# A change to a kernel

A Trainium2 kernel in Tile for eight cores. Each change is traced through the code before it is run; then its result is given, and at the end why.

## The inputs

From the reference program:

~~~python
D_MODEL = 1024
BATCH = 1
SEQ = 2048
DEPTH = 2
CHUNK = 64
N_EVEN = (DEPTH + 1) // 2
N_ODD = DEPTH // 2
A_WIDTH = D_MODEL // 2
A_HEAD_DIM = 128
A_HEADS = A_WIDTH // A_HEAD_DIM
A_SUB = 8
A_NSUB = CHUNK // A_SUB
B_WIDTH = D_MODEL // 2
B_HEAD_DIM = 64
B_HEADS = B_WIDTH // B_HEAD_DIM
B_DECAY_LORA = 64
B_ICL_LORA = 64
B_VRES_LORA = 32
C_WIDTH = D_MODEL
C_BLOCKS = 4
C_BLOCK_DIM = C_WIDTH // C_BLOCKS
C_CONV = 4
C_POW = 8.0
EVEN_SPLITS = (A_WIDTH, 2 * A_WIDTH, 3 * A_WIDTH, 4 * A_WIDTH, 4 * A_WIDTH + B_WIDTH, 4 * A_WIDTH + 2 * B_WIDTH, 4 * A_WIDTH + 3 * B_WIDTH, 4 * A_WIDTH + 4 * B_WIDTH)
EVEN_COLS = 4 * A_WIDTH + 5 * B_WIDTH
ODD_COLS = 2 * C_WIDTH
DEEPNORM_ALPHA = (2.0 * DEPTH) ** 0.25
DEEPNORM_BETA = (8.0 * DEPTH) ** -0.25
LN_EPS = 1e-5
RMS_EPS = 1e-6
B_GN_EPS = B_HEAD_DIM * 1e-5
kernel_name = 'hybrid_hgrn2_rwkv7_rglru_deepnorm_encoder'
_first_inputs = setup_float32
_narrow_inputs = setup_float32
~~~

The reference program's inputs, by name, type and shape, before any split over the cores:

~~~text
x: bfloat16 [1, 2048, 1024]
c: bfloat16 [1, 1024]
ada_w: bfloat16 [2, 1024, 3072]
ada_b: bfloat16 [2, 3072]
ln_g: bfloat16 [2, 1024]
ln_b: bfloat16 [2, 1024]
ev_w_in: bfloat16 [1, 1024, 4608]
ev_w_out: bfloat16 [1, 1024, 1024]
a_lb_logits: bfloat16 [1, 512]
a_norm_g: bfloat16 [1, 512]
b_mu: bfloat16 [1, 5, 512]
b_w0: bfloat16 [1, 512]
b_w1: bfloat16 [1, 512, 64]
b_w2: bfloat16 [1, 64, 512]
b_a0: bfloat16 [1, 512]
b_a1: bfloat16 [1, 512, 64]
b_a2: bfloat16 [1, 64, 512]
b_kk: bfloat16 [1, 512]
b_ka: bfloat16 [1, 512]
b_rk: bfloat16 [1, 8, 64]
b_gn_g: bfloat16 [1, 512]
b_gn_b: bfloat16 [1, 512]
b_vmu: bfloat16 [0, 512]
b_v0: bfloat16 [0, 512]
b_v1: bfloat16 [0, 512, 32]
b_v2: bfloat16 [0, 32, 512]
od_w_in: bfloat16 [1, 1024, 2048]
od_conv_w: bfloat16 [1, 4, 1024]
od_conv_b: bfloat16 [1, 1024]
od_wa: bfloat16 [1, 4, 256, 256]
od_ba: bfloat16 [1, 4, 256]
od_wx: bfloat16 [1, 4, 256, 256]
od_bx: bfloat16 [1, 4, 256]
od_lam: bfloat16 [1, 1024]
od_w_out: bfloat16 [1, 1024, 1024]
~~~

## The kernel

This version passes the check below. Parts that the changes do not touch are left out, as marked.

~~~python
import ml_dtypes
import numpy as np
import concourse.bass as bass
from concourse import mybir
from concourse.libnrt import PhysicalAddress, get_dma_mask_from_physical
from concourse.replica_groups import logical_to_physical_core_id
ACT = mybir.ActivationFunctionType
ALU = mybir.AluOpType
AX = mybir.AxisListType
BF = mybir.dt.bfloat16
F32 = mybir.dt.float32
U16 = mybir.dt.uint16
GROUPS = [list(range(8))]
SQRT2 = 2.0 ** 0.5
EXPM05 = float(np.exp(-0.5))
LEVELS_A = (1, 2, 4, 8, 16)
LEVELS_B = (1, 2, 4, 8, 16, 32, 64)
def input_shard_spec():
    ax = ("core_a", "core_b", "hbm")
    r = {"ada_w": (None, None, ax), "ada_b": (None, ax), "b_rk": (None, ax, None), "b_w2": (None, None, ax), "b_a2": (None, None, ax)}
    for nm in ("b_w0", "b_a0", "b_kk", "b_ka", "b_gn_g", "b_gn_b"):
        r[nm] = (None, ax)
    return r
def _constants():
# ... lines 25 to 28 left out
    incl = (p <= f).astype(np.float32)
# ... lines 30 to 44 left out
    cf = np.concatenate([eye, np.tile((np.arange(8) % 2)[None, :], (128, 1))], 1).astype(np.float32)
    return c16.astype(ml_dtypes.bfloat16), cu, cf
def kernel(tc, ins, outs):
    nc = tc.nc
    V, S, G, T = nc.vector, nc.scalar, nc.gpsimd, nc.tensor
# ... lines 50 to 52 left out
    c16n, cun, cfn = _constants()
    def tt(out, a, b, op=ALU.mult, e=None):
        (e or V).tensor_tensor(out=out, in0=a, in1=b, op=op)
    def ts(out, a, s1, s2=None, op0=ALU.mult, op1=ALU.add, e=None):
        if s2 is None:
            (e or V).tensor_scalar(out=out, in0=a, scalar1=s1, scalar2=None, op0=op0)
        else:
            (e or V).tensor_scalar(out=out, in0=a, scalar1=s1, scalar2=s2, op0=op0, op1=op1)
    def stt(out, a, s, b, op0=ALU.mult, op1=ALU.add):
        V.scalar_tensor_tensor(out=out, in0=a, scalar=s, in1=b, op0=op0, op1=op1)
    def act(out, a, f, bias=None, scale=None):
        kw = {}
        if bias is not None:
            kw["bias"] = bias
        if scale is not None:
            kw["scale"] = scale
        S.activation(out=out, in_=a, func=f, **kw)
    from contextlib import ExitStack
    with ExitStack() as es:
        sp = es.enter_context(tc.sbuf_pool(name="sp", bufs=1))
        CLS = [(2064, 13), (4224, 10), (8192, 4), (16384, 4)]
        CLSA = [(2048, 8), (4608, 2)]
        SHARED = ("GT", "hp", "wl", "gAt0", "gAt1", "yc", "yn", "CAH", "cxa", "tr", "sin")
        class Pool:
            def __init__(self, cls, pre):
                self.cls, self.pre = cls, pre
            def tile(self, shape, dt, name=None, tag=None):
                n = 4 if dt == F32 else 2
                for d in shape[1:]:
                    n *= d
                if name in SHARED:
                    flat = sp.tile([128, 512], BF, name=name, tag="c1024", bufs=6)
                    v = flat[0:shape[0], 0:n // 2]
                    v = v.bitcast(dt) if dt != BF else v
                    nm = "abcdef"[:len(shape) - 1]
                    return v.rearrange("p (" + " ".join(nm) + ") -> p " + " ".join(nm), **{a: d for a, d in zip(nm, shape[1:])}) if len(shape) > 2 else v
                if n <= 1024:
                    return sp.tile(list(shape), dt, name=name, **({"tag": tag} if tag else {}))
                for sz, bufs in self.cls:
                    if n <= sz:
                        flat = sp.tile([128, sz // 2], BF, name=name, tag=f"{self.pre}{sz}", bufs=bufs)
                        v = flat[0:shape[0], 0:n // 2]
                        if dt != BF:
                            v = v.bitcast(dt)
                        if len(shape) > 2:
                            nm = "abcdef"[:len(shape) - 1]
                            v = v.rearrange("p (" + " ".join(nm) + ") -> p " + " ".join(nm), **{a: d for a, d in zip(nm, shape[1:])})
                        return v
                raise ValueError((name, n))
        cp = sb = Pool(CLS, "c")
        ap_ = Pool(CLSA, "a")
        pz = es.enter_context(tc.psum_pool(name="pz", bufs=6))
        pa = es.enter_context(tc.psum_pool(name="pa", bufs=2))
        def sml(dt=F32, shape=(128, 512)):
            return pz.tile(list(shape), dt, name="sml", tag="sml")
        def smlA(dt=F32, shape=(128, 512)):
            return pa.tile(list(shape), dt, name="smlA", tag="smlA")
        def big(shape=(128, 512), f=None):
            return [(f or sml)(shape=shape) for _ in range(2)]
        def sa_(shape, dt=BF, name="t"):
            return ap_.tile(list(shape), dt, name=name)
        def st(shape, dt=BF, name="t"):
            return sb.tile(list(shape), dt, name=name)
        ld_ = nc.sync.dma_start
        la_ = nc.scalar.dma_start
        cT = cp.tile([128, 8], BF, name="cT")
        SM1 = cp.tile([14, 128], BF, name="SM1")
        cI = cp.tile([128, 128], BF, name="cI")
        ada = cp.tile([128, 2, 8, 384], BF, name="ada")
        xo = cp.tile([128, 2, 1024], BF, name="xo")
        VR = cp.tile([8, 2, 64], BF, name="VR")
# ... lines 124 to 133 left out
        wB = cp.tile([128, 8, 4, 64], BF, name="wB")
        wl = cp.tile([128, 4, 2, 64], BF, name="wl")
        wz = cp.tile([128, 8, 512], BF, name="wz")
        lo2 = cp.tile([128, 64], BF, name="lo2")
        c16 = cp.tile([128, c16n.shape[1] - 128], BF, name="c16")
        cf = cp.tile([128, cfn.shape[1]], F32, name="cf")
        cu = cp.tile([128, cun.shape[1]], U16, name="cu")
# ... lines 141 to 150 left out
        def loads_after_mod0(mo):
            V.tensor_copy(out=wB[0:1, 0, 0, 0:1], in_=mo[0:1, 0:1])
            with tc.manual_schedule(engines={mybir.EngineType.SP}):
                for q in range(4):
                    ld_(out=wB[:, :, q, :], in_=evB[q][:, :, bass.ds(pid * 64, 64)])
        ident = cI[:]
# ... lines 157 to 160 left out
        mA = [cu[:, 32 * i:32 * i + 32] for i in range(6)]
        mB = [cu[:, 192 + 128 * i:192 + 128 * i + 128] for i in range(7)]
        identf = cf[:, 0:128]
        epsc = cp.tile([128, 3], F32, name="epsc")
# ... lines 165 to 167 left out
        def sqrt_warm(after):
            w = cp.tile([1, 2], F32, name="warm")
            ts(w[:, 0:1], after, 0.0, 1.0)
            act(w[:, 1:2], w[:, 0:1], ACT.Sqrt)
        psm = sml(BF, (128, 16))
        T.transpose(psm[:, 0:14], SM1[:], ident[0:14, 0:14])
        sm1 = cp.tile([128, 14], BF, name="sm1")
        V.tensor_copy(out=sm1[:], in_=psm[:, 0:14])
        adab = sm1[:, 0:6].rearrange("p (l g) -> p l g", l=2)
        muz = sm1[:, 6:14].rearrange("p (q m) -> p q m", q=2)
        cth = cp.tile([128, 8], F32, name="cth")
        cond = cp.tile([128, 8], BF, name="cond")
# ... lines 180 to 184 left out
        def mod_send(l):
# ... lines 186 to 189 left out
            mo = cp.tile([128, 4], F32, name=f"mo{l}")
# ... lines 191 to 194 left out
            me = cp.tile([128, 8, 4], F32, name=f"me{l}")
# ... lines 196 to 200 left out
        def mod_recv(l):
            md = cp.tile([128, 24], F32, name=f"md{l}")
            V.tensor_copy(out=md[:].rearrange("p (r i) -> p r i", i=3), in_=mes[l][:, :, 0:3])
            ts(md[:, 8:24], md[:, 8:24], 1.0, op0=ALU.add)
            mods[l] = md
            return md
        mod_send(0)
        md = mod_recv(0)
        hTo = cp.tile([128, 8, 2, 128], BF, name="hTo")
# ... lines 210 to 221 left out
        HH = [cp.tile([128, 2, 8, 2, 2, 128], BF, name=f"H{q}") for q in range(2)]
        H = [HH[q // 2][:, q % 2] for q in range(4)]
        hall = cp.tile([128, 8, 2, 2, 128], BF, name="hall")
        hp = st([128, 2, 2, 128], name="hp")
        wA = cp.tile([128, 8, 4, 128], BF, name="wA")
        gnb = cp.tile([128, 2, 64], BF, name="gnb")
        ang = cp.tile([128, 128], BF, name="ang")
        SM2 = cp.tile([80, 128], BF, name="SM2")
        wo = [None, None]
        lnr = cp.tile([128, 2, 2, 1024], BF, name="lnr")
        V.tensor_copy(out=lo2[0:1, 0:1], in_=hTo[0:1, 7, 0, 0:1])
        with tc.manual_schedule(engines={mybir.EngineType.SP}):
            ld_(out=lo2[0:64, :], in_=ins["b_w2"][0])
            ld_(out=lo2[64:128, :], in_=ins["b_a2"][0])
            ld_(out=c16[:], in_=nc.inline_tensor(np.ascontiguousarray(c16n[:, 128:]), name="c16d")[:])
        PEQ = {mybir.EngineType.PE}
        ORD = tc.manual_schedule(engines={mybir.EngineType.PE, mybir.EngineType.Activation, mybir.EngineType.DVE})
        rst = cp.tile([128, 8, 128], BF, name="rst")
        G.memset(rst[:], 1.0)
        G.memset(rst[:, :, 0:1], 0.0)
        U = [st([128, 1032], name=f"U{q}") for q in range(3)]
        for q in range(3):
            G.memset(U[q][0:64, 0:1], 0.0)
        ORD.__enter__()
        with tc.collective(replica_groups=GROUPS, shared_outs=[h[:] for h in H] + [hall[:]], sems=5) as cc:
            incs = []
            for q in range(4):
                incs.append(cc.remote_dma_broadcast_einops(
                    H[q][:].rearrange("p r k c t -> p r (k c t)"), hTo[:, 2 * q:2 * q + 2].rearrange("p k c t -> p (k c t)"),
                    remote_sem=cc.sems[q], repeat="R p f -> S p R f"))
            wl1 = cp.tile([128, 2, 4, 2, 64], BF, name="wl1")
# ... lines 253 to 280 left out
        vf = cp.tile([128, 8], F32, name="vf")
        V.tensor_copy(out=vf[:], in_=psv[:])
        V.tensor_copy(out=wA[0:1, 0, 0, 0:1], in_=hp[0:1, 0, 0, 0:1])
        with tc.manual_schedule(engines={mybir.EngineType.SP}):
# ... lines 285 to 295 left out
            for i, nm in enumerate(("b_gn_g", "b_gn_b")):
                ld_(out=gnb[:, i, :], in_=ins[nm][0].unsqueeze(0).broadcast_to([128, 64]))
            ld_(out=ang[:], in_=ins["a_norm_g"][0][bass.ds(head * 128, 128)].unsqueeze(0).broadcast_to([128, 128]))
            for l in range(2):
                for i, nm in enumerate(("ln_g", "ln_b")):
                    ld_(out=lnr[:, l, i, :], in_=ins[nm][l].unsqueeze(0).broadcast_to([128, 1024]))
        om = cp.tile([128, 3], F32, name="om")
        ts(om[:], vf[:, 0:3], -1.0, 1.0)
        nkk = cp.tile([128, 1], F32, name="nkk")
        ts(nkk[:], vf[:, 5:6], -1.0)
        half = cp.tile([128, 4], F32, name="half")
        ts(half[:, 0:2], vf[:, 3:5], 0.5)
        ts(half[:, 2:3], vf[:, 6:7], 0.5)
        ts(half[:, 3:4], vf[:, 6:7], -0.5, 1.0)
        P = [[[sml() for n in range(2)] for c in range(2)], [[(sml, smlA)[c]() for n in range(2)] for c in range(2)]]
        def bpass(pr_, ks):
            for k in ks:
                for c in range(2):
                    for n in range(2):
                        T.matmul(P[pr_][c][n][:], lhsT=wB[:, k, 2 * pr_:2 * pr_ + 2, :].rearrange("p q n -> p (q n)"),
                                 rhs=H[k // 2][:, 4 * n:4 * n + 4, k % 2, c, :], start=(k == 0), stop=(k == 7))
        bpass(0, range(8))
        bpass(1, range(6))
        graw = st([128, 1024], name="graw")
        def evac(q, c, n, e):
            pr_, lo = {1: (0, 0), 2: (0, 64), 0: (1, 0), 3: (1, 64)}[q]
            src = P[pr_][c][n][lo:lo + 64, :]
            dst = graw[64 * c:64 * c + 64, 512 * n:512 * n + 512] if q == 3 else U[q][64 * c:64 * c + 64, 1 + 512 * n:513 + 512 * n]
            if e is S:
                act(dst, src, ACT.Copy)
            else:
                e.tensor_copy(out=dst, in_=src)
        def halo_(q):
            V.tensor_copy(out=U[q][64:128, 0:1], in_=U[q][0:64, 1024:1025])
        for n in range(2):
# ... lines 331 to 339 left out
        for c in range(2):
# ... lines 341 to 346 left out
            act(hidf[0:64, 1024 * c:1024 * c + 1024], hidf[0:64, 1024 * c:1024 * c + 1024], ACT.Tanh)
        halo_(1)
        rkv = [st([128, 1024], name=f"lp{q}") for q in range(3)]
        def lerp(q):
            tmp = st([128, 1024], name="lerp_t")
            ts(tmp[:], U[q][:, 0:1024], vf[:, q:q + 1])
            stt(rkv[q][:], U[q][:, 1:1025], om[:, q:q + 1], tmp[:])
        rB, kB, vB = rkv
        lerp(1)
        kkn = st([128, 1024], name="kkn")
        ts(kkn[:], kB[:], nkk[:])
        k2 = st([128, 1024], name="k2")
        tt(k2[:], kkn[:], kkn[:])
        tha = st([128, 1024], F32, name="tha")
        ld = st([128, 1024], F32, name="ld")
        for q, (dst, hc) in enumerate(((ld, 0), (tha, 1))):
            pl = big()
            for n in range(2):
# ... lines 365 to 367 left out
            for n in range(2):
                act(dst[:, 512 * n:512 * n + 512], pl[n][:], ACT.Tanh, scale=0.5, bias=half[:, hc:hc + 1])
        bpass(1, (6, 7))
        pn = big()
# ... lines 372 to 376 left out
        qh = sa_([128, 8, 128], name="qh")
        q0 = sa_([128, 8, 128], name="q0")
        khA = sa_([128, 8, 128], name="khA")
        fA = sa_([128, 1024], F32, name="fA")
        q0f = q0[:].rearrange("p r t -> p (r t)")
        khf = khA[:].rearrange("p r t -> p (r t)")
        qhf = qh[:].rearrange("p r t -> p (r t)")
        def qf_mm(qi):
            pps = []
            for n in range(2):
                pp = sml()
                for k in range(8):
                    T.matmul(pp[:], lhsT=wA[:, k, qi, :], rhs=H[k // 2][:, 4 * n:4 * n + 4, k % 2, bass.ds(par, 1), :].rearrange("p r c t -> p r (c t)"),
                             start=(k == 0), stop=(k == 7))
                pps.append(pp)
            return pps
        pq_ = qf_mm(0)
        ts(ld[:], ld[:], -0.5 * EXPM05, -0.5 * EXPM05)
        Bc = st([128, 8, 128], F32, name="Bc")
        Bcf = Bc[:].rearrange("p j t -> p (j t)")
        V.tensor_tensor_scan(out=Bcf, data0=rst[:].rearrange("p j t -> p (j t)"), data1=ld[:], initial=0.0, op0=ALU.mult, op1=ALU.add)
        cm = cp.tile([128, 8], F32, name="cm")
        V.tensor_copy(out=cm[:], in_=Bc[:, :, 63])
        gs_ = cp.tile([128, 8], F32, name="gs_")
        tt(Bc[:], Bc[:], cm[:].unsqueeze(2).broadcast_to([128, 8, 128]), ALU.subtract)
        S.preload_act_table_set("natural_log_exp_and_others")
        act(rs[:], rs[:], ACT.Ln)
        rsb = st([128, 1024], name="rsb")
        act(rsb[:], rs[:], ACT.Exp, scale=-0.5)
        E1 = st([128, 1024], name="E1")
        E2 = st([128, 1024], name="E2")
        ecn = cp.tile([128, 8], F32, name="ecn")
        ec0 = cp.tile([128, 1], F32, name="ec0")
        act(ecn[:], cm[:], ACT.Exp, scale=-1.0)
        act(E1[:], Bcf, ACT.Exp)
        act(E2[:], Bcf, ACT.Exp, scale=-1.0)
        halo_(2)
        lerp(2)
        for n in range(2):
            evac(0, 0, n, V)
        for n in range(2):
            act(q0f[:, 512 * n:512 * n + 512], pq_[n][:], ACT.Copy)
        pf_ = qf_mm(1)
        for n in range(2):
            evac(0, 1, n, S)
        for c in range(2):
            for n in range(2):
                evac(3, c, n, S)
        iA = sa_([128, 8, 128], name="iA")
        gA = sa_([128, 8, 128], name="gA")
        def ig_mm(rh):
            pi = sml(shape=(128, 2, 2, 128))
            for r in range(2):
                for k in range(8):
                    T.matmul(pi[:, r].rearrange("p q n -> p (q n)"), lhsT=H[k // 2][:, 2 * rh + r, k % 2, bass.ds(par, 1), :].rearrange("p c t -> p (c t)"),
                             rhs=wA[:, k, 2:4, :].rearrange("p q n -> p (q n)"), start=(k == 0), stop=(k == 7))
            rl = slice(2 * rh, 2 * rh + 2)
            act(iA[:, rl], pi[:, :, 0, :], ACT.Copy)
            act(gA[:, rl], pi[:, :, 1, :], ACT.Copy)
        nicl = st([128, 1024], name="nicl")
        ts(nicl[:], tha[:], -0.5, -0.5)
        AR = st([128, 8, 2, 128], name="AR")
        Bt = st([128, 8, 128], name="Bt")
        Kt = st([128, 8, 128], name="Kt")
        def jt(t):
            return t[:].rearrange("p (j t) -> p j t", j=8)
        tt(kkn[:], kkn[:], rsb[:])
        tt(nicl[:], nicl[:], kkn[:])
        tt(AR[:, :, 0, 0], jt(kkn)[:, :, 0], ecn[:])
        tt(AR[:, :, 0, 1:128], jt(kkn)[:, :, 1:128], jt(E1)[:, :, 0:127])
        tt(Bt[:], jt(nicl), jt(E2))
        SC = st([128, 2, 8, 4, 128], name="SC")
        SCf = SC[:].rearrange("p c j q t -> p (c j) q t")
        strict, incl = mask4[:, 0:1, :].broadcast_to([128, 4, 128]), mask4[:, 1:2, :].broadcast_to([128, 4, 128])
        def score_mm(ty, g):
            ps = sml(shape=(128, 4, 128))
            for i in range(4):
                j, pr = 4 * (g % 2) + i, slice(64 * (g // 2), 64 * (g // 2) + 64)
                T.matmul(ps[:, i, :], lhsT=(Bt, Kt)[ty // 2][pr, j, :], rhs=AR[pr, j, ty % 2, :], start=True, stop=True)
            return ps
        def score(ty, gs=range(4)):
            for g in gs:
                gl = slice(4 * g, 4 * g + 4)
                ps = score_mm(ty, g)
                act(SCf[:, gl, ty, :], ps[:], ACT.Copy)
                tt(SCf[:, gl, ty, :], SCf[:, gl, ty, :], incl if ty % 2 else strict, e=G)
        def halves(t, m, odd):
            return t.rearrange("p (b two m) -> p b two m", two=2, m=m)[:, :, odd, :]
        def halves4(t, m, odd):
            return t.rearrange("p g (b two m) -> p g b two m", two=2, m=m)[:, :, :, odd, :]
        idb = ident.unsqueeze(1).broadcast_to([128, 16, 128])
        Y = st([128, 16, 128], name="Y")
        Q = st([128, 16, 128], name="Q")
        G.tensor_copy(out=Y[:], in_=idb)
        G.memset(Q[:], 0.0)
        X = st([128, 16, 128], name="X")
        pns = [score_mm(0, g) for g in range(4)]
        for g in range(4):
            gl = slice(4 * g, 4 * g + 4)
            tt(SCf[:, gl, 0, :], pns[g][:], strict)
            V.copy_predicated(out=halves4(Y[:, gl], 1, 1), mask=halves(mB[0], 1, 1).unsqueeze(1).broadcast_to([128, 4, 64, 1]), data=halves4(SCf[:, gl, 0, :], 1, 1))
            px = sml(BF, (128, 4, 128))
            for i in range(4):
                T.transpose(px[:, i, :], Y[:, 4 * g + i, :], ident)
            act(X[:, gl], px[:], ACT.Copy)
        kfac = st([128, 1024], name="kfac")
        kh = st([128, 1024], name="kh")
        def k_side():
            halo_(0)
            lerp(0)
            ts(kfac[:], tha[:], half[:, 2:3], half[:, 3:4])
            tt(kh[:], kB[:], kfac[:])
            tt(Kt[:], jt(kh), jt(E2))
            tt(AR[:, :, 1, :], jt(rB), jt(E1))
            V.tensor_copy(out=gs_[:], in_=Bc[:, :, 127])
            tt(gs_[:, 0:7], gs_[:, 0:7], cm[:, 1:8], ALU.add)
            act(gs_[:], gs_[:], ACT.Exp)
            act(ec0[:], cm[:, 0:1], ACT.Exp)
        bon = st([128, 1024], name="bon")
        RW = st([128, 2, 8, 2, 64], name="RW")
        TBK = st([128, 8, 2, 2, 64], name="TBK")
        bs = cp.tile([128, 8, 2], F32, name="bs")
        VG = st([128, 8, 2, 2, 64], name="VG")
        gvt = st([128, 8, 2, 64], name="gvt")
        gAt = sa_([128, 8, 128], name="gAt")
        def vg_major(n):
            pt = sml(BF, (128, 4, 2, 128))
            for j in range(4):
                tl = slice(128 * (4 * n + j), 128 * (4 * n + j) + 128)
                T.transpose(pt[:, j, 0, :], vB[:, tl], ident)
                T.transpose(pt[:, j, 1, :], graw[:, tl], ident)
            act(VG[:, 4 * n:4 * n + 4].rearrange("p j q c n -> p j q (c n)"), pt[:], ACT.Copy)
        def token_major(j4s):
            for j4 in j4s:
                pt = sml(BF, (128, 2, 3, 128))
                for jj in range(2):
                    j = 2 * j4 + jj
                    T.transpose(pt[:, jj, 0, :], AR[:, j, 0, :], ident)
                    T.transpose(pt[:, jj, 1, :], Bt[:, j, :], ident)
                    T.transpose(pt[:, jj, 2, :], Kt[:, j, :], ident)
                V.tensor_copy(out=RW[:, :, 2 * j4:2 * j4 + 2, 0, :], in_=pt[:, :, 0, :].rearrange("p j (c n) -> p c j n", c=2))
                act(TBK[:, 2 * j4:2 * j4 + 2].rearrange("p j q c n -> p j q (c n)"), pt[:, :, 1:3, :], ACT.Copy)
        def bonus():
            stt(bon[:], rB[:], vf[:, 7:8], kh[:], op0=ALU.mult, op1=ALU.mult)
            pbn = sml(shape=(128, 8, 2))
            for j in range(8):
                T.matmul(pbn[:, j, :], lhsT=bon[:, 128 * j:128 * j + 128], rhs=bd2, start=True, stop=True)
            V.tensor_copy(out=bs[:], in_=pbn[:])
        DGb = ap_.tile([128, 8, 32], BF, name="DGb")
        G.memset(DGb[:], 0.0)
        PT = sa_([128, 8, 128], name="PT")
        G.memset(PT[:], 0.0)
        lst = {"D": fA[:], "poff": None}
        def a_prep():
            for n in range(2):
                act(fA[:, 512 * n:512 * n + 512], pf_[n][:], ACT.Tanh, scale=0.5)
            ts(khf, fA[:], -0.5, 0.5, e=G)
            ts(fA[:], fA[:], 0.5, 0.5, e=G)
            tt(qhf, q0f, fA[:], e=G)
        def dscore(kk_, qq_):
            pd = smlA(shape=(128, 8, 32))
            for r in range(8):
                for b in range(4):
                    T.matmul(pd[32 * b:32 * b + 32, r, :], lhsT=kk_[:, r, 32 * b:32 * b + 32], rhs=qq_[:, r, 32 * b:32 * b + 32], start=True, stop=True)
            return pd
        def dpred(pd, mask):
            V.copy_predicated(out=DGb[:], mask=mask.unsqueeze(1).broadcast_to([128, 8, 32]), data=pd[:])
        def a_level(li):
            m = (1, 2, 4, 8, 16, 32, 64)[li]
            D = lst["D"]
            nb = 1024 // (2 * m)
            if m <= 16:
                lst["pd"] = (dscore(khA, qh), mA[li + 1])
            else:
                if lst["poff"] is None:
                    lst["poff"] = big((128, 4, 128), smlA)
                poff = lst["poff"]
                for r in range(8):
                    for b in range(128 // (2 * m)):
                        o = 2 * m * b
                        T.matmul(poff[r // 4][o:o + m, r % 4, o + m:o + 2 * m], lhsT=khA[:, r, o:o + m], rhs=qh[:, r, o + m:o + 2 * m], start=True, stop=True)
            Dv = D.rearrange("p (n two) -> p n two", two=2)
            q4 = qhf.rearrange("p (n two m) -> p n two m", two=2, m=m)
            k4 = khf.rearrange("p (n two m) -> p n two m", two=2, m=m)
            tt(q4[:, :, 1, :], q4[:, :, 1, :], Dv[:, :, 0:1].broadcast_to([128, nb, m]), e=G)
            tt(k4[:, :, 0, :], k4[:, :, 0, :], Dv[:, :, 1:2].broadcast_to([128, nb, m]), e=G)
            Dn = ap_.tile([128, nb], F32, name=f"Dn{m}")
            tt(Dn[:], Dv[:, :, 0], Dv[:, :, 1], e=G)
            lst["D"] = Dn[:]
        def mv_():
            for c in range(2):
                pv = sml(shape=(128, 8, 64))
                for j in range(8):
                    T.matmul(pv[:, j, :], lhsT=SC[:, c, j, 2, :], rhs=VG[:, j, 0, c, :], start=True, stop=True)
                act(RW[:, c, :, 1, :], pv[:], ACT.Copy)
        cvf = cp.tile([128, 10, 8], F32, name="cvf")
        hb = cp.tile([128, 2, 8], F32, name="hb")
        sp4 = cp.tile([128, 8], F32, name="sp4")
        sa = cp.tile([128, 8], F32, name="sa")
        nsp4 = cp.tile([128, 8], F32, name="nsp4")
        def vec1():
            psc = sml(BF, (128, 80))
            T.transpose(psc[:], SM2[:], ident[0:80, 0:80])
            V.tensor_copy(out=cvf[:].rearrange("p a b -> p (a b)"), in_=psc[:])
            ts(hb[:], cvf[:, 5:7, :], 0.5)
            ts(sa[:], cvf[:, 7, :], -1.0)
            tt(sa[:], sa[:], cvf[:, 7, :], ALU.min)
            act(sa[:], sa[:], ACT.Exp)
            act(sa[:], sa[:], ACT.Ln, bias=1.0)
            ts(sp4[:], cvf[:, 7, :], -1.0, 0.0, op1=ALU.max)
            tt(sp4[:], sp4[:], sa[:], ALU.add)
            ts(nsp4[:], sp4[:], -4.0)
            ts(sp4[:], sp4[:], 4.0)
        def gate_tanh():
            act(gvt[:], VG[:, :, 1].rearrange("p j c n -> p j (c n)").rearrange("p j (c n) -> p j c n", c=2), ACT.Tanh, scale=0.5)
            act(gAt[:], gA[:], ACT.Tanh, scale=0.5)
        GBt = [None, None]
        def gbt(l):
            gb = big()
            for k in range(8):
                T.matmul(gb[k // 4][:, 128 * (k % 4):128 * (k % 4) + 128], lhsT=mods[l][:, 16 + k:17 + k].broadcast_to([128, 128]), rhs=identf, start=True, stop=True)
            GBt[l] = st([128, 1024], name=f"GBt{l}")
            for n in range(2):
                act(GBt[l][:, 512 * n:512 * n + 512], gb[n][:], ACT.Copy, scale=0.5 / SQRT2)
        P1 = st([128, 2, 8, 64], name="P1")
        P2 = st([128, 2, 8, 64], name="P2")
        def gnw(i):
            return gnb[:, i, :].unsqueeze(1).unsqueeze(1).broadcast_to([128, 2, 8, 64])
        def gn_prep():
            gv = VG[:, :, 1].rearrange("p j c n -> p c j n")
            gt_ = gvt[:].rearrange("p j c n -> p c j n")
            tt(gvt[:], gvt[:], VG[:, :, 1], e=G)
            tt(gvt[:], gvt[:], VG[:, :, 1], ALU.add, e=G)
            tt(P1[:], gnw(0), gt_, e=G)
            tt(P2[:], VG[:, :, 0].rearrange("p j c n -> p c j n"), bs[:].rearrange("p j c -> p c j").unsqueeze(3).broadcast_to([128, 2, 8, 64]), e=G)
            tt(P2[:], P2[:], gnw(1), ALU.add, e=G)
            tt(P2[:], P2[:], gt_, e=G)
        def diag0():
            lst["pd"] = (dscore(khA, q0), mA[0])
        def apred():
            dpred(*lst["pd"])
        def L(f, *a):
            return lambda: f(*a)
        def wo0_load():
            wo[0] = cp.tile([128, 8, 1024], BF, name="wo0")
            ld_(out=wo[0][:], in_=ins["ev_w_out"][0].rearrange("(k p) n -> p k n", p=128))
        MID = {
            1: [L(mod_send, 1), wo0_load, L(ig_mm, 0), L(vg_major, 0)],
            2: [L(token_major, (0, 1)), L(vg_major, 1), L(ig_mm, 1), L(diag0)],
            3: [L(score, 2, (0, 1)), L(token_major, (2, 3)), L(a_level, 0)],
            4: [L(score, 2, (2, 3)), L(score, 1, (0, 1)), L(a_level, 1), L(ig_mm, 2)],
            5: [L(score, 1, (2, 3)), L(mv_), L(a_level, 2), L(ig_mm, 3), L(vec1)],
            6: [L(score, 3), L(a_level, 3), L(gate_tanh), L(gbt, 0)],
        }
        END = {
            1: [L(k_side), L(a_prep)],
            2: [L(apred)],
            3: [L(apred)],
            4: [L(apred), L(bonus), L(mod_recv, 1)],
            5: [L(apred)],
            6: [L(apred)],
        }
        for lv in range(1, 7):
            m = LEVELS_B[lv]
            for g in range(4):
                gl = slice(4 * g, 4 * g + 4)
                pq = sml(shape=(128, 4, 64 // m, m))
                for i in range(4):
                    T.matmul(pq[:, i], lhsT=SCf[:, 4 * g + i, 0, :], rhs=halves(X[:, 4 * g + i, :], m, 0), start=True, stop=True)
                if g == 3:
                    V.tensor_copy(out=halves4(Q[:, gl], m, 0), in_=pq[:])
                else:
                    act(halves4(Q[:, gl], m, 0), pq[:], ACT.Copy)
            for f in MID[lv]:
                f()
            for g in range(4):
                gl = slice(4 * g, 4 * g + 4)
                py = sml(shape=(128, 4, 64 // m, m))
                for i in range(4):
                    T.matmul(py[:, i], lhsT=Q[:, 4 * g + i, :], rhs=halves(Y[:, 4 * g + i, :], m, 1), start=True, stop=True)
                V.copy_predicated(out=halves4(Y[:, gl], m, 1), mask=halves(mB[lv], m, 1).unsqueeze(1).broadcast_to([128, 4, 64 // m, m]), data=py[:])
            if lv < 6:
                m2 = 2 * m
                for g in range(4):
                    gl = slice(4 * g, 4 * g + 4)
                    px = sml(shape=(128, 4, 64 // m2, m2))
                    for i in range(4):
                        T.matmul(px[:, i], lhsT=Y[:, 4 * g + i, :], rhs=halves(ident, m2, 0), start=True, stop=True)
                    if g >= 2:
                        V.tensor_copy(out=halves4(X[:, gl], m2, 0), in_=px[:])
                    else:
                        act(halves4(X[:, gl], m2, 0), px[:], ACT.Copy)
            for f in END[lv]:
                f()
        def wo_scale(l):
            for k in range(8):
                tt(wo[l][:, k, :], wo[l][:, k, :], GBt[l][:], e=G)
        gn_prep()
        tt(gAt[:], gAt[:], gA[:], e=G)
        tt(gA[:], gAt[:], gA[:], ALU.add, e=G)
        tt(gA[:], gA[:], ang[:].unsqueeze(1).broadcast_to([128, 8, 128]), e=G)
        wo_scale(0)
        WZ = st([128, 16, 2, 64], name="WZ")
        RWf = RW[:].rearrange("p c j q n -> p (c j) (q n)")
        for g in range(4):
            pw = sml(shape=(128, 4, 128))
            for i in range(4):
                T.matmul(pw[:, i, :], lhsT=Y[:, 4 * g + i, :], rhs=RWf[:, 4 * g + i, :], start=True, stop=True)
            act(WZ[:, 4 * g:4 * g + 4].rearrange("p j q n -> p j (q n)"), pw[:], ACT.Copy)
        a_level(4)
        apred()
        a_level(5)
        a_level(6)
        D, poff = lst["D"], lst["poff"]
        GT = st([128, 8, 64], name="GT")
        GH = st([128, 8, 64], F32, name="GH")
        pg = sml(shape=(128, 8, 64))
        for j in range(8):
            for c in range(2):
                T.matmul(pg[64 * c:64 * c + 64, j, :], lhsT=WZ[:, 8 * c + j, 0, :], rhs=TBK[:, j, 0, c, :], start=True, stop=True)
        tt(GT[:], pg[:], eye64.unsqueeze(1).broadcast_to([128, 8, 64]), ALU.add)
        ph = sml(shape=(128, 8, 64))
        for j in range(8):
            for c in range(2):
                T.matmul(ph[64 * c:64 * c + 64, j, :], lhsT=TBK[:, j, 0, c, :], rhs=WZ[:, 8 * c + j, 1, :], start=True, stop=False)
                T.matmul(ph[64 * c:64 * c + 64, j, :], lhsT=TBK[:, j, 1, c, :], rhs=VG[:, j, 0, c, :], start=False, stop=True)
        tt(GH[:], ph[:], gs_[:].unsqueeze(2).broadcast_to([128, 8, 64]))
        Rh = st([128, 8, 128], name="Rh")
        for jh in range(2):
# ... lines 706 to 708 left out
                    jj = 4 * jh + j
                    T.matmul(pr_[64 * c:64 * c + 64, j, :], lhsT=WZ[:, 8 * c + jj, 0, :], rhs=SC[:, c, jj, 1, :], start=True, stop=True)
            tt(Rh[:, 4 * jh:4 * jh + 4, :], pr_[:], AR[:, 4 * jh:4 * jh + 4, 1, :], ALU.add)
        for h in range(2):
            rl = slice(4 * h, 4 * h + 4)
            act(PT[0:64, rl, 64:128], poff[h][0:64, :, 64:128], ACT.Copy)
            act(PT[0:32, rl, 32:64], poff[h][0:32, :, 32:64], ACT.Copy)
            act(PT[64:96, rl, 96:128], poff[h][64:96, :, 96:128], ACT.Copy)
        KT = sa_([128, 8, 128], name="KT")
        pk = sml(BF, (128, 8, 128))
        for r in range(8):
            T.transpose(pk[:, r, :], khA[:, r, :], ident)
        act(KT[:], pk[:], ACT.Copy)
        pds = big((128, 4, 128), smlA)
        for r in range(8):
            T.matmul(pds[r // 4][:, r % 4, :], lhsT=KT[:, r, :], rhs=iA[:, r, :], start=True, stop=True)
        SL = sa_([128, 9, 128], F32, name="SL")
        G.memset(SL[:, 0, :], 0.0)
        cD = cp.tile([128, 9], F32, name="cD")
        flag = cp.tile([128, 1], F32, name="flag")
        V.tensor_copy(out=flag[:], in_=cf[:, bass.ds(pid + 128, 1)])
        V.tensor_copy(out=cD[:, 0:1], in_=flag[:])
# ... lines 731 to 734 left out
        def sl_step(r):
            stt(SL[:, r + 1, :], SL[:, r, :], D[:, r:r + 1], pds[r // 4][:, r % 4, :])
        def sl_end():
            V.tensor_copy(out=sfin[:], in_=SL[:, 8, :])
        def cd_step(r):
            tt(cD[:, r + 1:r + 2], cD[:, r:r + 1], D[:, r:r + 1])
        def pt_diag(b):
            bl = slice(32 * b, 32 * b + 32)
            V.tensor_copy(out=PT[bl, :, bl], in_=DGb[bl])
        def st_step(r):
            stt(STt[:, r, :], sin[:], cD[:, r:r + 1], SL[:, r, :])
        def sin_():
            V.tensor_copy(out=sin[:], in_=sall[:, bass.ds(head * 2, 1), :].rearrange("p r n -> p (r n)"))
# ... lines 748 to 750 left out
        SBb = cp.tile([128, 8, 2, 64], BF, name="SBb")
        SBa = cp.tile([128, 8, 128], BF, name="SBa")
        pys = [None, None]
        def gn_ops(c):
            py = pys[c]
            Ysq = st([128, 8, 64], F32, name="Ysq")
            s1 = cp.tile([128, 8], F32, name=f"s1{c}")
            s2 = cp.tile([128, 8], F32, name=f"s2{c}")
            m2 = cp.tile([128, 8], F32, name=f"m2{c}")
            yc = sb.tile([128, 8, 64], BF, name="yc", tag="yc")
            yn = sb.tile([128, 8, 64], BF, name="yn", tag="yn")
            def bc(t):
                return t[:].unsqueeze(2).broadcast_to([128, 8, 64])
# ... lines 764 to 773 left out
        FILL = {0: [[lambda r=r: sl_step(r)] for r in range(8)], 1: []}
# ... lines 775 to 819 left out
        os_ = cp.tile([128, 8], F32, name="os_")
        V.tensor_reduce(out=os_[:], in_=osq[:], axis=AX.X, op=ALU.add)
# ... lines 822 to 824 left out
        V.reciprocal(out=os_[:], in_=os_[:])
        on = sa_([128, 8, 128], name="on")
# ... lines 827 to 830 left out
        RCa = cp.tile([128, 8, 128], BF, name="RCa")
        RCb = cp.tile([128, 2, 8, 64], BF, name="RCb")
# ... lines 833 to 839 left out
        DW = st([128, 8, 4, 128], name="DW")
        for m in range(8):
            for kk in range(4):
                act(DW[:, m, kk, :], ident, ACT.Copy, scale=cvf[:, kk, m:m + 1])
        w1 = []
        for i in range(2):
            w = cp.tile([128, 8, 1024], BF, name=f"w1{i}")
            nc.sync.dma_start(out=w[:], in_=ins["od_w_in"][0].rearrange("(k p) n -> p k n", p=128)[:, :, 1024 * i:1024 * i + 1024])
            w1.append(w)
        wo[1] = cp.tile([128, 8, 1024], BF, name="wo1")
        nc.sync.dma_start(out=wo[1][:], in_=ins["od_w_out"][0].rearrange("(k p) n -> p k n", p=128))
        wg = cp.tile([128, 2, 8, 256], BF, name="wg")
        for i, nm in enumerate(("od_wa", "od_wx")):
            nc.sync.dma_start(out=wg[:, i], in_=ins[nm][0].rearrange("g (m p) n -> p (g m) n", p=128))
        wo_scale(1)
        def outproj(mix, xin, l, korder, each=None):
            py = [big() for _ in range(2)]
            for c in range(2):
                for n in range(2):
                    T.matmul(py[c][n][:], lhsT=ident, rhs=xin[:, c, 512 * n:512 * n + 512], start=True, stop=False)
            for k in korder:
                if each is not None:
                    each(k)
                for c in range(2):
                    for n in range(2):
                        T.matmul(py[c][n][:], lhsT=mix(k, c), rhs=wo[l][:, k, 512 * n:512 * n + 512], start=False, stop=(k == korder[-1]))
            return py
        def lnorm(py, l, xn, done=None):
            st6 = sb.tile([128, 2, 2, 6], F32, name="st6", tag="st6")
            mv = sb.tile([128, 2, 3], F32, name="mv", tag="mv")
# ... lines 870 to 896 left out
        a1 = cp.tile([128, 2, 8], F32, name="a1")
# ... lines 898 to 913 left out
        V.tensor_copy(out=tail[:], in_=h1[:, :, :, 128:131])
# ... lines 915 to 918 left out
        HL = st([128, 17, 8, 3], name="HL")
# ... lines 920 to 928 left out
        XC = st([128, 8, 2, 132], name="XC")
# ... lines 930 to 938 left out
        ssum = cp.tile([128, 8, 2], F32, name="ssum")
        def proj(m0):
            pt = sml(shape=(128, 2, 256))
            for mm in range(2):
                m = m0 + mm
                for k in range(8):
                    T.matmul(pt[:, mm, :], lhsT=w1[m // 8][:, k, 128 * (m % 8):128 * (m % 8) + 128], rhs=h1[:, k, :, 3:131], start=(k == 0), stop=(k == 7))
            return pt
        def xproj(g):
            pt = proj(2 * g)
            act(XC[:, 2 * g:2 * g + 2, :, 3:131], pt[:].rearrange("p m (c t) -> p m c t", c=2), ACT.Copy)
        def halo():
            ph = smlA(shape=(128, 8, 2, 3))
            for m in range(8):
                for k in range(8):
                    T.matmul(ph[:, m], lhsT=w1[0][:, k, 128 * m:128 * m + 128], rhs=h1[:, k, :, 0:3], start=(k == 0), stop=(k == 7))
            V.tensor_copy(out=XC[:, :, :, 0:3], in_=ph[:])
# ... lines 956 to 980 left out
        def gproj(g):
            pt = proj(8 + 2 * g)
            ml = slice(2 * g, 2 * g + 2)
            act(g1t[:, ml], pt[:], ACT.Tanh, scale=0.5)
            stt(sg[:, ml], g1t[:, ml], 1.0, pt[:], op0=ALU.add, op1=ALU.mult)
        with tc.manual_schedule(engines=PEQ):
# ... lines 987 to 1001 left out
        as_ = cp.tile([128, 8, 2], F32, name="as_")
        V.tensor_copy(out=as_[:], in_=a4[:, :, :, 0])
        V.memset(a4[:, :, :, 0], 0.0)
        h4 = hs[:].rearrange("p m (c t) -> p m c t", c=2)
        def scan(g):
            gl = slice(2 * g, 2 * g + 2)
            V.tensor_tensor_scan(out=hs[:, gl].rearrange("p m t -> p (m t)"), data0=av[:, gl].rearrange("p m t -> p (m t)"),
                                 data1=Tt[:, gl].rearrange("p m t -> p (m t)"), initial=0.0, op0=ALU.mult, op1=ALU.add)
# ... lines 1010 to 1016 left out
        cxo = cp.tile([128, 8, 2, 2], F32, name="cxo")
# ... lines 1018 to 1020 left out
        V.tensor_copy(out=cxo[:, :, :, 1], in_=h4[:, :, :, 127])
        cxa = cp.tile([128, 8, 32], F32, name="cxa")
# ... lines 1023 to 1026 left out
        CAH = cp.tile([128, 2, 8, 2, 8], F32, name="CAH")
# ... lines 1028 to 1031 left out
        PHs = cp.tile([128, 8, 17], F32, name="PHs")
        V.memset(PHs[:, :, 0:1], 0.0)
        PHo = cp.tile([128, 8, 16], F32, name="PHo")
        V.tensor_tensor_scan(out=PHo[:].rearrange("p m s -> p (m s)"), data0=CAH[:, 0].rearrange("p m c r -> p (m c r)"),
                             data1=CAH[:, 1].rearrange("p m c r -> p (m c r)"), initial=0.0, op0=ALU.mult, op1=ALU.add)
        V.tensor_copy(out=PHs[:, :, 1:17], in_=PHo[:])
        hin = cp.tile([128, 8, 2], F32, name="hin")
# ... lines 1039 to 1044 left out
        def gated(k):
            if k % 2 == 0:
                g, gl = k // 2, slice(k, k + 2)
                scan(g)
                tt(mix1[:, gl].rearrange("p m c t -> p m (c t)"), hs[:, gl], sg[:, gl])
        xn1 = st([128, 2, 1024], name="xn1")
        py1 = outproj(lambda k, c: mix1[:, k, c, :], x1, 1, range(8), gated)
        OA = [cp.tile([128, 7, 1024], BF, name=f"OA{c}") for c in range(2)]
        od = outs[0][0].rearrange("(c r p) d -> p c r d", c=2, p=128)
        def done(c):
            tt(xn1[:, c, :], xn1[:, c, :], lnr[:, 1, 0, :])
            tt(xn1[:, c, :], xn1[:, c, :], lnr[:, 1, 1, :], ALU.add)
        lnorm(py1, 1, xn1, done)
        SRC = ((1, 2, 3), (4, 5), (6, 7))
# ... lines 1059 to 1080 left out
~~~

## The check

Each version is built for the chip and then run in the instruction-level simulator with its race detector on. The run must end, and the outputs must be finite and agree with the reference within bounds. A version can fail by a data race, a semaphore race, a deadlock, NaN or inf, wrong values, a read of memory that it has not written, or a refusal by the build. The simulator fills memory that was never written with NaN and refuses most reads of bytes that still belong to an earlier tile. Tile gives a tile its slot at its first write; tiles of one tag take their slots in the order in which the code first writes them, while other ready work may be reordered; a deadlock over slots is found when the kernel is built. The race detector takes semaphore waits and drains, with what follows from them, as order. Queue order serves between TensorE's matmuls and transposes, except in the row-tile case below; on another engine it does not order a compute instruction's write after an earlier compute instruction's read, whatever the distance. It also counts as data races, when nothing orders them, two engines on one PSUM bank and 32-partition quadrant, reads included; two matmuls from different row tiles of one tiling mode into one bank and quadrant; and two Pool instructions in which different Q7 cores both read or both write the same 16 partitions, the cores being counted from each operand's start partition. A wait on an engine's compute instruction covers its earlier compute instructions. Most reads of SBUF or PSUM bytes last written under another tensor's name are refused, padding included.

## Change 1, to the kernel above

~~~diff
--- before.py
+++ after.py
@@ -235,7 +235,7 @@
             ld_(out=lo2[64:128, :], in_=ins["b_a2"][0])
             ld_(out=c16[:], in_=nc.inline_tensor(np.ascontiguousarray(c16n[:, 128:]), name="c16d")[:])
         PEQ = {mybir.EngineType.PE}
-        ORD = tc.manual_schedule(engines={mybir.EngineType.PE, mybir.EngineType.Activation, mybir.EngineType.DVE})
+        ORD = tc.manual_schedule(engines={mybir.EngineType.PE, mybir.EngineType.Activation, mybir.EngineType.DVE, mybir.EngineType.Pool})
         rst = cp.tile([128, 8, 128], BF, name="rst")
         G.memset(rst[:], 1.0)
         G.memset(rst[:, :, 0:1], 0.0)
@@ -307,6 +307,15 @@
         ts(half[:, 0:2], vf[:, 3:5], 0.5)
         ts(half[:, 2:3], vf[:, 6:7], 0.5)
         ts(half[:, 3:4], vf[:, 6:7], -0.5, 1.0)
+        idb = ident.unsqueeze(1).broadcast_to([128, 16, 128])
+        Y = st([128, 16, 128], name="Y")
+        Q = st([128, 16, 128], name="Q")
+        G.tensor_copy(out=Y[:], in_=idb)
+        G.memset(Q[:], 0.0)
+        DGb = ap_.tile([128, 8, 32], BF, name="DGb")
+        PT = sa_([128, 8, 128], name="PT")
+        G.memset(DGb[:], 0.0)
+        G.memset(PT[:], 0.0)
         P = [[[sml() for n in range(2)] for c in range(2)], [[(sml, smlA)[c]() for n in range(2)] for c in range(2)]]
         def bpass(pr_, ks):
             for k in ks:
@@ -357,6 +366,8 @@
         ts(kkn[:], kB[:], nkk[:])
         k2 = st([128, 1024], name="k2")
         tt(k2[:], kkn[:], kkn[:])
+        halo_(2)
+        lerp(2)
         tha = st([128, 1024], F32, name="tha")
         ld = st([128, 1024], F32, name="ld")
         for q, (dst, hc) in enumerate(((ld, 0), (tha, 1))):
@@ -407,21 +418,38 @@
         E2 = st([128, 1024], name="E2")
         ecn = cp.tile([128, 8], F32, name="ecn")
         ec0 = cp.tile([128, 1], F32, name="ec0")
+        for n in range(2):
+            act(q0f[:, 512 * n:512 * n + 512], pq_[n][:], ACT.Copy)
         act(ecn[:], cm[:], ACT.Exp, scale=-1.0)
         act(E1[:], Bcf, ACT.Exp)
         act(E2[:], Bcf, ACT.Exp, scale=-1.0)
-        halo_(2)
-        lerp(2)
-        for n in range(2):
-            evac(0, 0, n, V)
-        for n in range(2):
-            act(q0f[:, 512 * n:512 * n + 512], pq_[n][:], ACT.Copy)
+        cvf = cp.tile([128, 10, 8], F32, name="cvf")
+        hb = cp.tile([128, 2, 8], F32, name="hb")
+        sp4 = cp.tile([128, 8], F32, name="sp4")
+        sa = cp.tile([128, 8], F32, name="sa")
+        nsp4 = cp.tile([128, 8], F32, name="nsp4")
+        psc = sml(BF, (128, 80))
+        T.transpose(psc[:], SM2[:], ident[0:80, 0:80])
+        V.tensor_copy(out=cvf[:].rearrange("p a b -> p (a b)"), in_=psc[:])
+        ts(hb[:], cvf[:, 5:7, :], 0.5)
+        ts(sa[:], cvf[:, 7, :], -1.0)
+        tt(sa[:], sa[:], cvf[:, 7, :], ALU.min)
+        act(sa[:], sa[:], ACT.Exp)
+        act(sa[:], sa[:], ACT.Ln, bias=1.0)
+        def vec1():
+            ts(sp4[:], cvf[:, 7, :], -1.0, 0.0, op1=ALU.max)
+            tt(sp4[:], sp4[:], sa[:], ALU.add)
+            ts(nsp4[:], sp4[:], -4.0)
+            ts(sp4[:], sp4[:], 4.0)
         pf_ = qf_mm(1)
         for n in range(2):
-            evac(0, 1, n, S)
-        for c in range(2):
+            evac(0, 0, n, S)
+        def rg_evac():
             for n in range(2):
-                evac(3, c, n, S)
+                evac(0, 1, n, S)
+            for c in range(2):
+                for n in range(2):
+                    evac(3, c, n, S)
         iA = sa_([128, 8, 128], name="iA")
         gA = sa_([128, 8, 128], name="gA")
         def ig_mm(rh):
@@ -458,18 +486,20 @@
             for g in gs:
                 gl = slice(4 * g, 4 * g + 4)
                 ps = score_mm(ty, g)
+                if ty == 3:
+                    tt(SCf[:, gl, ty, :], ps[:], incl)
+                    continue
                 act(SCf[:, gl, ty, :], ps[:], ACT.Copy)
                 tt(SCf[:, gl, ty, :], SCf[:, gl, ty, :], incl if ty % 2 else strict, e=G)
         def halves(t, m, odd):
             return t.rearrange("p (b two m) -> p b two m", two=2, m=m)[:, :, odd, :]
         def halves4(t, m, odd):
             return t.rearrange("p g (b two m) -> p g b two m", two=2, m=m)[:, :, :, odd, :]
-        idb = ident.unsqueeze(1).broadcast_to([128, 16, 128])
-        Y = st([128, 16, 128], name="Y")
-        Q = st([128, 16, 128], name="Q")
-        G.tensor_copy(out=Y[:], in_=idb)
-        G.memset(Q[:], 0.0)
         X = st([128, 16, 128], name="X")
+        kfac = st([128, 1024], name="kfac")
+        kh = st([128, 1024], name="kh")
+        ts(kfac[:], tha[:], half[:, 2:3], half[:, 3:4])
+        tt(kh[:], kB[:], kfac[:])
         pns = [score_mm(0, g) for g in range(4)]
         for g in range(4):
             gl = slice(4 * g, 4 * g + 4)
@@ -479,14 +509,11 @@
             for i in range(4):
                 T.transpose(px[:, i, :], Y[:, 4 * g + i, :], ident)
             act(X[:, gl], px[:], ACT.Copy)
-        kfac = st([128, 1024], name="kfac")
-        kh = st([128, 1024], name="kh")
         def k_side():
+            tt(Kt[:], jt(kh), jt(E2))
             halo_(0)
             lerp(0)
-            ts(kfac[:], tha[:], half[:, 2:3], half[:, 3:4])
-            tt(kh[:], kB[:], kfac[:])
-            tt(Kt[:], jt(kh), jt(E2))
+        def r_side():
             tt(AR[:, :, 1, :], jt(rB), jt(E1))
             V.tensor_copy(out=gs_[:], in_=Bc[:, :, 127])
             tt(gs_[:, 0:7], gs_[:, 0:7], cm[:, 1:8], ALU.add)
@@ -522,17 +549,14 @@
             for j in range(8):
                 T.matmul(pbn[:, j, :], lhsT=bon[:, 128 * j:128 * j + 128], rhs=bd2, start=True, stop=True)
             V.tensor_copy(out=bs[:], in_=pbn[:])
-        DGb = ap_.tile([128, 8, 32], BF, name="DGb")
-        G.memset(DGb[:], 0.0)
-        PT = sa_([128, 8, 128], name="PT")
-        G.memset(PT[:], 0.0)
         lst = {"D": fA[:], "poff": None}
-        def a_prep():
+        def f_tanh():
             for n in range(2):
                 act(fA[:, 512 * n:512 * n + 512], pf_[n][:], ACT.Tanh, scale=0.5)
-            ts(khf, fA[:], -0.5, 0.5, e=G)
-            ts(fA[:], fA[:], 0.5, 0.5, e=G)
-            tt(qhf, q0f, fA[:], e=G)
+        def a_prep():
+            ts(khf, fA[:], -0.5, 0.5)
+            ts(fA[:], fA[:], 0.5, 0.5)
+            tt(qhf, q0f, fA[:])
         def dscore(kk_, qq_):
             pd = smlA(shape=(128, 8, 32))
             for r in range(8):
@@ -546,7 +570,7 @@
             D = lst["D"]
             nb = 1024 // (2 * m)
             if m <= 16:
-                lst["pd"] = (dscore(khA, qh), mA[li + 1])
+                lst.setdefault("q", []).append((dscore(khA, qh), mA[li + 1]))
             else:
                 if lst["poff"] is None:
                     lst["poff"] = big((128, 4, 128), smlA)
@@ -569,24 +593,6 @@
                 for j in range(8):
                     T.matmul(pv[:, j, :], lhsT=SC[:, c, j, 2, :], rhs=VG[:, j, 0, c, :], start=True, stop=True)
                 act(RW[:, c, :, 1, :], pv[:], ACT.Copy)
-        cvf = cp.tile([128, 10, 8], F32, name="cvf")
-        hb = cp.tile([128, 2, 8], F32, name="hb")
-        sp4 = cp.tile([128, 8], F32, name="sp4")
-        sa = cp.tile([128, 8], F32, name="sa")
-        nsp4 = cp.tile([128, 8], F32, name="nsp4")
-        def vec1():
-            psc = sml(BF, (128, 80))
-            T.transpose(psc[:], SM2[:], ident[0:80, 0:80])
-            V.tensor_copy(out=cvf[:].rearrange("p a b -> p (a b)"), in_=psc[:])
-            ts(hb[:], cvf[:, 5:7, :], 0.5)
-            ts(sa[:], cvf[:, 7, :], -1.0)
-            tt(sa[:], sa[:], cvf[:, 7, :], ALU.min)
-            act(sa[:], sa[:], ACT.Exp)
-            act(sa[:], sa[:], ACT.Ln, bias=1.0)
-            ts(sp4[:], cvf[:, 7, :], -1.0, 0.0, op1=ALU.max)
-            tt(sp4[:], sp4[:], sa[:], ALU.add)
-            ts(nsp4[:], sp4[:], -4.0)
-            ts(sp4[:], sp4[:], 4.0)
         def gate_tanh():
             act(gvt[:], VG[:, :, 1].rearrange("p j c n -> p j (c n)").rearrange("p j (c n) -> p j c n", c=2), ACT.Tanh, scale=0.5)
             act(gAt[:], gA[:], ACT.Tanh, scale=0.5)
@@ -603,38 +609,44 @@
         def gnw(i):
             return gnb[:, i, :].unsqueeze(1).unsqueeze(1).broadcast_to([128, 2, 8, 64])
         def gn_prep():
-            gv = VG[:, :, 1].rearrange("p j c n -> p c j n")
             gt_ = gvt[:].rearrange("p j c n -> p c j n")
-            tt(gvt[:], gvt[:], VG[:, :, 1], e=G)
-            tt(gvt[:], gvt[:], VG[:, :, 1], ALU.add, e=G)
-            tt(P1[:], gnw(0), gt_, e=G)
             tt(P2[:], VG[:, :, 0].rearrange("p j c n -> p c j n"), bs[:].rearrange("p j c -> p c j").unsqueeze(3).broadcast_to([128, 2, 8, 64]), e=G)
             tt(P2[:], P2[:], gnw(1), ALU.add, e=G)
+            stt(gvt[:], gvt[:], 1.0, VG[:, :, 1], op0=ALU.add, op1=ALU.mult)
+            tt(P1[:], gnw(0), gt_, e=G)
             tt(P2[:], P2[:], gt_, e=G)
+        def ga_prep():
+            stt(gAt[:], gAt[:], 1.0, gA[:], op0=ALU.add, op1=ALU.mult)
+            tt(gA[:], gAt[:], ang[:].unsqueeze(1).broadcast_to([128, 8, 128]), e=G)
+        def wo_scale(l, ks, e):
+            for k in ks:
+                tt(wo[l][:, k, :], wo[l][:, k, :], GBt[l][:], e=e)
         def diag0():
-            lst["pd"] = (dscore(khA, q0), mA[0])
+            lst["q"] = [(dscore(khA, q0), mA[0])]
         def apred():
-            dpred(*lst["pd"])
+            for x in lst["q"]:
+                dpred(*x)
+            lst["q"] = []
         def L(f, *a):
             return lambda: f(*a)
         def wo0_load():
             wo[0] = cp.tile([128, 8, 1024], BF, name="wo0")
             ld_(out=wo[0][:], in_=ins["ev_w_out"][0].rearrange("(k p) n -> p k n", p=128))
         MID = {
-            1: [L(mod_send, 1), wo0_load, L(ig_mm, 0), L(vg_major, 0)],
-            2: [L(token_major, (0, 1)), L(vg_major, 1), L(ig_mm, 1), L(diag0)],
-            3: [L(score, 2, (0, 1)), L(token_major, (2, 3)), L(a_level, 0)],
+            1: [L(ig_mm, 0), L(rg_evac)],
+            2: [L(token_major, (0, 1)), L(f_tanh), L(ig_mm, 1), L(vg_major, 0)],
+            3: [L(score, 2, (0, 1)), L(token_major, (2, 3)), L(diag0), L(vg_major, 1)],
             4: [L(score, 2, (2, 3)), L(score, 1, (0, 1)), L(a_level, 1), L(ig_mm, 2)],
-            5: [L(score, 1, (2, 3)), L(mv_), L(a_level, 2), L(ig_mm, 3), L(vec1)],
-            6: [L(score, 3), L(a_level, 3), L(gate_tanh), L(gbt, 0)],
+            5: [L(score, 1, (2, 3)), L(mv_), L(gate_tanh), L(a_level, 3), L(ig_mm, 3), L(gbt, 0)],
+            6: [L(score, 3), L(a_level, 5)],
         }
         END = {
-            1: [L(k_side), L(a_prep)],
-            2: [L(apred)],
-            3: [L(apred)],
-            4: [L(apred), L(bonus), L(mod_recv, 1)],
-            5: [L(apred)],
-            6: [L(apred)],
+            1: [L(k_side), L(mod_send, 1), wo0_load, L(vec1)],
+            2: [L(a_prep), L(r_side)],
+            3: [L(apred), L(a_level, 0), L(bonus)],
+            4: [L(apred), L(a_level, 2), L(apred), L(mod_recv, 1)],
+            5: [L(apred), L(a_level, 4), L(gn_prep), L(wo_scale, 0, (0, 1), V)],
+            6: [L(a_level, 6), L(ga_prep), L(wo_scale, 0, (2, 3), V)],
         }
         for lv in range(1, 7):
             m = LEVELS_B[lv]
@@ -668,14 +680,6 @@
                         act(halves4(X[:, gl], m2, 0), px[:], ACT.Copy)
             for f in END[lv]:
                 f()
-        def wo_scale(l):
-            for k in range(8):
-                tt(wo[l][:, k, :], wo[l][:, k, :], GBt[l][:], e=G)
-        gn_prep()
-        tt(gAt[:], gAt[:], gA[:], e=G)
-        tt(gA[:], gAt[:], gA[:], ALU.add, e=G)
-        tt(gA[:], gA[:], ang[:].unsqueeze(1).broadcast_to([128, 8, 128]), e=G)
-        wo_scale(0)
         WZ = st([128, 16, 2, 64], name="WZ")
         RWf = RW[:].rearrange("p c j q n -> p (c j) (q n)")
         for g in range(4):
@@ -683,10 +687,6 @@
             for i in range(4):
                 T.matmul(pw[:, i, :], lhsT=Y[:, 4 * g + i, :], rhs=RWf[:, 4 * g + i, :], start=True, stop=True)
             act(WZ[:, 4 * g:4 * g + 4].rearrange("p j q n -> p j (q n)"), pw[:], ACT.Copy)
-        a_level(4)
-        apred()
-        a_level(5)
-        a_level(6)
         D, poff = lst["D"], lst["poff"]
         GT = st([128, 8, 64], name="GT")
         GH = st([128, 8, 64], F32, name="GH")
@@ -851,7 +851,7 @@
         wg = cp.tile([128, 2, 8, 256], BF, name="wg")
         for i, nm in enumerate(("od_wa", "od_wx")):
             nc.sync.dma_start(out=wg[:, i], in_=ins[nm][0].rearrange("g (m p) n -> p (g m) n", p=128))
-        wo_scale(1)
+        wo_scale(1, range(8), G)
         def outproj(mix, xin, l, korder, each=None):
             py = [big() for _ in range(2)]
             for c in range(2):
~~~

### Trace

1. The hunks in order.
   - ORD gains the Pool engine.
   - Y, Q, DGb, PT and their Pool fills move ahead of `bpass`.
   - `halo_(2)`, `lerp(2)` move ahead of `tha`/`ld`.
   - `q0f` copies move up. cvf, hb, sa and the `psc` transpose move ahead of `pf_`, and `vec1` keeps only the sp4 part.
   - `evac(0,0,..)` goes to ScalarE; the remaining evacuations of P[1] become `rg_evac`.
   - `score` type 3 masks straight from PSUM on VectorE; kfac and kh move up.
   - `k_side` splits off `r_side`; `a_prep` splits off `f_tanh` and goes to VectorE.
   - `a_level` appends to `lst["q"]`, and `apred` drains that list.
   - `gn_prep`, `ga_prep`, `wo_scale(l, ks, e)` are rewritten; MID and END are reordered; the tail calls after the level loop are removed; `wo_scale(1, range(8), G)`.

2. Pool ordering and early fills. `idb` needs `ident = cI[:]`, printed far above. Y, Q, DGb and PT are written under their own names before any read. Pool instructions such as `G.tensor_copy(out=Y[:], in_=idb)` touch SBUF only, which GpSimd may do. Nothing here waits on later Pool work.

3. PSUM tag `sml`, 6 slots. P[1][0][0..1] are now held until `rg_evac` in MID[1], and `pf_` until `f_tanh` in MID[2]. Do four `pns` tiles fit in the remaining 2 slots? `score_mm(0,2)` waits for pns[0], which is released by `tt(SCf[:, gl, 0, :], pns[g][:], strict)`; that needs only pns[0]. The third and fourth follow pns[0] and pns[1], and px(0) follows pns[2], whose reader needs no later PE instruction. So the chain advances. In level 1 each pq tile is evacuated before the next pair needs its slot.

4. PSUM tag `smlA`, 2 slots. P[1][1][0..1] hold both until MID[1]; `diag0` is in MID[3]. The queue then runs as follows:
   - MID[3]: q=[diag]; END[3]: apred empties it, then level 0 gives q=[l0].
   - MID[4]: level 1 gives q=[l0,l1], 2 slots; END[4]: apred, level 2, apred.
   - MID[5]: q=[l3]; END[5]: apred, then level 4 gives q=[l4].
   - MID[6]: level 5 takes `poff`, two tiles, once l4's last matmul has released its slot.

   No cycle follows. END[6] is `[L(a_level, 6), L(ga_prep), L(wo_scale, 0, (2, 3), V)]`: no `apred` is printed after level 4, so the l4 product never reaches DGb and its 16-wide off-diagonal blocks stay zero. That is a value fault.

5. SBUF tag c4224, 10 slots, since Bc now lives until `r_side` in END[2]. At the first write of VG in MID[2] the printed live tiles are xo, cu (at least 1088 columns of 2 bytes, 2176 bytes), Y, Q, Bc, AR, X, RW, TBK and VG: 10. tha ended at kfac, ld at the scan, wB at `bpass(1, (6, 7))`. That fits exactly; whether a tile in the omitted lines also lives there cannot be seen.

6. SBUF tag a2048, 8 slots: PT, q0, qh, khA, iA, gA, gAt, Dn1 make 8. KT comes later, after q0 has ended. Each of the first eight therefore receives a slot that no earlier tile used.

7. Early `halo_(2)` and `lerp(2)`. They read U[2], evacuated from P[0] in lines left out; no printed evacuation of q=2 lies between the new and the old place. U[2][0:64, 0:1] has its memset. Operands are SBUF tiles and a [P,1] scalar, legal for VectorE.

8. `vec1` split. sa is written by `ts(sa[:], cvf[:, 7, :], -1.0)` and passes through Exp and Ln before `tt(sp4[:], sp4[:], sa[:], ALU.add)` in END[1]. Exp and Ln come after `S.preload_act_table_set("natural_log_exp_and_others")`, and the Trainium skill's page "ScalarE: Activation LUTs" says that set holds both. Closed.

9. `rg_evac` and `k_side`. U[0] second half is written in MID[1], and `halo_(0)` reads it in END[1]. graw is written in MID[1] and read by `vg_major` in MID[2] and MID[3]. kh and E2 exist before Kt. rB from END[1] and E1 serve `r_side` in END[2], while `score(1, ..)` starts in MID[4]; `token_major` reads AR type 0, Bt and Kt only. The orders hold.

10. `a_prep` on VectorE. fA is written by `f_tanh` in MID[2] and read in END[2]; khA and qh follow, and `diag0` in MID[3] uses khA and q0. `score(3)`: one PSUM input and an SBUF mask, legal for VectorE under the one-PSUM-input rule.

11. `gate_tanh`, moved from MID[6] to MID[5]. It reads whole tiles: `act(gAt[:], gA[:], ACT.Tanh, scale=0.5)`, r = 0 to 7. Who writes gA? `ig_mm(rh)` writes `gA[:, rl]` with `rl = slice(2 * rh, 2 * rh + 2)`.
    - `ig_mm` 0 in MID[1]: r 0 to 1.
    - `ig_mm` 1 in MID[2]: r 2 to 3.
    - `ig_mm` 2 in MID[4]: r 4 to 5.
    - `ig_mm` 3 in MID[5]: r 6 to 7.

    Is the last one ahead of the read? The list is `[L(score, 1, (2, 3)), L(mv_), L(gate_tanh), L(a_level, 3), L(ig_mm, 3), L(gbt, 0)]`, called left to right, so the read stands before the write. Both are ScalarE instructions, and ORD fixes ScalarE to code order, so no reordering can rescue it. No printed fill covers gA. In the old text `gate_tanh` came one level after `ig_mm(3)`.

12. Consequence. gA[:, 6:8], 256 columns of 2 bytes per partition, is read with nothing written there under that name. By step 6 the slot is fresh, so the bytes are the simulator's NaN; if the slot had a former owner, the read would be refused. The result would go on through `ga_prep` into the gate.

13. `gvt` reads VG q=1, complete after MID[3]. In `gn_prep`, bs comes from `bonus` in END[3], and gvt from MID[5]. GBt[0] from MID[5] precedes `wo_scale` in END[5]. That call covers k 0, 1 and END[6] covers k 2, 3; k 4 to 7 of wo[0] are scaled in no printed line, a second value fault.

14. Weighing. Steps 4 and 13 give wrong finite values at the outputs. Step 11 comes earlier in the run and is certain on every schedule: a read of a quarter of gA before its only writer. The exact fit in step 5 is the sole possible build failure and rests on unseen lines. The forecast is an unwritten read at `gate_tanh`, with NaN onward as the alternative description.

Verdict before the run: it reads memory that it has not written, or goes out of bounds (chance of passing: 2 in 100).

### Result

The version read memory that it had not written, or went out of bounds.

~~~text
concourse.bass_interp.WorkerFailure: Worker process crashed during simulation: 2 (exit code 1), 3 (exit code 1), 4 (exit code 1)
Worker 2 raised RuntimeError: Attempt to read data for sbuf tensor gA_567 (id: 80) accessed memory that's partially uninitialized
(The other workers' errors are in this exception's `raised`, and on stderr.)
~~~

## Trying a fix

Step 11 found it: worker 2's "gA_567 (id: 80) ... partially uninitialized" is `gate_tanh` reading all of gA while r 6 and 7 await `ig_mm` 3. It must follow that call. Steps 4 and 13 give the other two omissions: one `apred`, and k 4 to 7 of wo[0].

~~~diff
--- before.py
+++ after.py
@@ -638,5 +638,5 @@
             3: [L(score, 2, (0, 1)), L(token_major, (2, 3)), L(diag0), L(vg_major, 1)],
             4: [L(score, 2, (2, 3)), L(score, 1, (0, 1)), L(a_level, 1), L(ig_mm, 2)],
-            5: [L(score, 1, (2, 3)), L(mv_), L(gate_tanh), L(a_level, 3), L(ig_mm, 3), L(gbt, 0)],
+            5: [L(score, 1, (2, 3)), L(mv_), L(a_level, 3), L(ig_mm, 3), L(gate_tanh), L(gbt, 0)],
             6: [L(score, 3), L(a_level, 5)],
         }
@@ -646,6 +646,6 @@
             3: [L(apred), L(a_level, 0), L(bonus)],
             4: [L(apred), L(a_level, 2), L(apred), L(mod_recv, 1)],
-            5: [L(apred), L(a_level, 4), L(gn_prep), L(wo_scale, 0, (0, 1), V)],
-            6: [L(a_level, 6), L(ga_prep), L(wo_scale, 0, (2, 3), V)],
+            5: [L(apred), L(a_level, 4), L(apred), L(gn_prep), L(wo_scale, 0, (0, 1), V)],
+            6: [L(a_level, 6), L(ga_prep), L(wo_scale, 0, (2, 3), V), L(wo_scale, 0, range(4, 8), G)],
         }
         for lv in range(1, 7):
~~~

All four `ig_mm` calls now precede `gate_tanh`, whose gvt and gAt still precede END[5] and END[6]. The second `apred` in END[5] reads level 4 before level 5 takes both smlA slots, so no slot cycle arises. Each k of wo[0] is scaled once. GBt0 lives slightly longer, with no c2064 tile first written meanwhile in code order. The remaining risk is a race or an early read in left-out lines, which the first message may have hidden. Chance of passing: 80 in 100.

The patched version passed the check.

The run confirms the patched set: no unwritten read, race or slot cycle, left-out lines included; a chip was not tried. It cures the order and restores both omitted steps, though no run tested the `apred` or the k 4 to 7 scaling alone. It gives up the tanh ahead of `ig_mm` 3, and the second `apred` leaves VectorE to wait on the level 4 scores in END[5]. The printed lists show no other place to mend.

## Why change 1 failed

The rule that decides comes from the check: a version can fail by a read of memory that it has not written, so a whole-tile read like that of `gate_tanh` needs every part of the tile written first. The kernel before the change had `ig_mm` 3 in MID[5] and `gate_tanh` in MID[6]. On a chip (not run) the tanh would take whatever bytes lay in that SBUF slot and give wrong gate values for r 6 and 7, since the instruction order itself is wrong.

The trace in hindsight. The forecast before the first run was right, by the true cause; step 11 decided it.

Step 12 is false at "The result would go on through `ga_prep` into the gate": the run stopped at the read itself. So a fresh slot did not let the read through; the message does not contradict that step's words on NaN bytes or on a former owner.

Step 9 is false at "`halo_(0)` reads it": `halo_` reads `U[q][0:64, 1024:1025]`, the first half, which `evac(0, 0, n, S)` writes right after `pf_ = qf_mm(1)`. The second half, written by `rg_evac` in MID[1], is read by `lerp(0)` in END[1]. The order holds all the same.

Step 14 is false at "before its only writer": `ga_prep` in END[6] also writes all of gA. It stands after the read as well, so the fault is the same.

Recounted and sound: ten printed tiles in c4224 (step 5), eight in a2048 (step 6), 256 columns of 2 bytes. The failing version got past the build, so the doubt in step 5, which rested on left-out lines, is settled.

The omissions of steps 4 and 13 hold by the printed code, but no run showed their wrong values: the first run stopped earlier, and the patched version has neither.

To carry over. When a change reorders lists of closures, check for each read that every part of the tile that it reads has been written by an earlier call, counting calls in the same list one by one. A part that is already written may be written again later.
